# A change to a kernel

A Trainium2 kernel in raw Bass. Each change is traced through the code before it is run; then its result is given, and at the end why.

## The inputs

From the reference program:

~~~python
D_MODEL = 1024
BATCH = 1
SEQ = 256
DEPTH = 1
HEAD_DIM = 64
GRID_W = 64
NA_HEADS = 8
NA_WIN_ROWS = 8
NA_WIN_COLS = 16
NA_QCOL_BLOCK = 16
NA_KCOL_BLOCK = NA_QCOL_BLOCK + NA_WIN_COLS
DIL_CONFIGS = ((128, 1), (512, 4), (2048, 16))
DIL_HEADS_PER_GROUP = 4
DIL_N_GROUPS = len(DIL_CONFIGS)
DIL_QBLOCK = 64
ROT_DIM = HEAD_DIM // 4
ROPE_THETA = 500000.0
NA_WIDTH = NA_HEADS * HEAD_DIM
DIL_WIDTH = DIL_N_GROUPS * DIL_HEADS_PER_GROUP * HEAD_DIM
DIL_OUT_WIDTH = DIL_HEADS_PER_GROUP * HEAD_DIM
IN_WIDTH = 3 * NA_WIDTH + 3 * DIL_WIDTH + 2 * D_MODEL
PEER_HEADS = 8
PEER_NKEYS = 128
PEER_NEXPERTS = PEER_NKEYS * PEER_NKEYS
PEER_QDIM = 256
PEER_TOPK = 16
PEER_CHUNK = 256
PLE_DIM = 256
RMS_EPS = 1e-6
CHUNK = 64
Q_BLOCK = 128
MIX_WIDTH = D_MODEL
POOL_WIDTH = MIX_WIDTH // 2
POOL_WINDOWS = (2, 4, 8, 16)
POOL_GROUPS = len(POOL_WINDOWS)
POOL_GROUP_DIM = POOL_WIDTH // POOL_GROUPS
ATTN_WIDTH = MIX_WIDTH - POOL_WIDTH
DIFF_HEAD_DIM = 64
D_FF = 2816
EPS = 1e-6
def setup_inputs(seed=0):
    out = dict(first_inputs(seed))
    for name, value in second_inputs(seed + 1).items():
        if name != "x":
            out[name + "_2"] = value
    return out
def setup_inputs(seed=0):
    import zlib
    import numpy as np
    out = dict(_drawn_inputs(seed))
    spreads = {}
    factors = {'qk_norm_na': 3.072,
     'qk_norm_dil': 3.832,
     'norm_ple': 5.058,
     'lambda_q1_2': 2.919,
     'conv_b_2': 5.147,
     'pool_scale_2': 2.752,
     'attn_norm_g_2': 3.005,
     'norm_ffn_g_2': 3.534}
    for name, (base, spread) in spreads.items():
        noise = np.random.default_rng([zlib.crc32(name.encode()), seed]).standard_normal(out[name].shape)
        drawn = base * np.exp(spread * noise) if base else spread * noise
        out[name] = jnp.asarray(drawn.astype(out[name].dtype))
    for name, factor in factors.items():
        out[name] = (out[name] * factor).astype(out[name].dtype)
    return out
~~~

## The kernel

This version passes the check below. Parts that the changes do not touch are left out, as marked.

~~~python
import math
from contextlib import ExitStack
import numpy as np
import concourse.bass as bass
from concourse import mybir
T = 256
NEG = -1.0e30
ROT_D = 16
NE = 128
TG = 32
W = T - TG
GROUPS = 128 // TG
NRAW = 4
NSPL = 3
# ... lines 15 to 45 left out
DENSE = (("w_in", 8, 30), ("wbna", 4, 8), ("gd", 8, 8), ("wbdil", 2, 8), ("gn", 8, 8), ("wout", 8, 8), ("wq", 8, 16),
         ("wple", 2, 8), ("wpg", 8, 8), ("w_in2", 8, 16), ("wo2", 8, 8), ("wup", 8, 44), ("wdn", 22, 8))
SLOT0 = {}
_at = 0
for _n, _k, _m in DENSE:
    SLOT0[_n] = _at
    _at += _k * _m // 8
NDENSE = _at
def load_order():
    order = [("D", i) for i in range(SLOT0["wple"])]
    order += [("U", u) for u in range(NE)] + [("V", v) for v in range(NE)]
    order += [("D", i) for i in range(SLOT0["wple"], NDENSE)]
    return order
NSLOT = len(load_order())
EXPERT = SLOT0["wple"]
AFTER = EXPERT + 2 * NE
# ... lines 62 to 72 stand in the diff
    while u < ROUTED:
        if u == ROUTED - 2:
            yield "turn", 0
        yield "u", u
# ... lines 77 to 83 left out
    while u < NE:
        if u >= NE - 4:
# ... lines 86 to 89 left out
    for j in range(NE):
        while ahead < min(j + 4, NE):
            yield "a", ahead
            ahead += 1
        if j == NE // 2:
# ... lines 95 to 98 left out
def first_steps():
    yield from (("pair", 0), ("lin", 2), ("qs", 0), ("qs", 1), ("lin", 3), ("qs", 2), ("lin", 4), ("qs", 3),
# ... lines 101 to 136 left out
    yield from ((n, kk) for n in range(2) for kk in range(21))
    yield from ((0, 21), (1, 21))
    yield from ((n, kk) for n in range(2, 8) for kk in range(22))
# ... lines 140 to 161 left out
    def up(self, name, *keys, by=1):
        self.n[name] = self.n.get(name, 0) + by
        for k in keys:
            self.value[k] = (name, self.n[name])
        return self.sem(name), by
    def at(self, *key):
        if self.dry and key not in self.value:
            return None, 0
        name, n = self.value[key]
        return self.sem(name), n
# ... lines 172 to 174 left out
    def then_inc(self, *a):
        return self
# ... lines 177 to 184 left out
    def wait_ge(self, sem, v):
        if v > 0 and self.seen.get(id(sem), 0) < v:
            self.seen[id(sem)] = v
            self.e.wait_ge(sem, v)
def build(nc, A):
# ... lines 190 to 200 left out
    with ctx:
        K = Count(lambda name: ctx.enter_context(nc.semaphore(name)))
        up, at, place = K.up, K.at, K.place
# ... lines 204 to 206 left out
            def take(self, name, w, dt=f32):
                return self.ctx.enter_context(nc.sbuf_tensor(name, [128, w], dt))[:, :]
# ... lines 209 to 231 left out
        PS = ctx.enter_context(nc.psum_tensor("PS", [128, 4096], f32))
        XT = XTt.rearrange("p (c t) -> p c t", c=8)
        HF = HFt.rearrange("p (c t) -> p c t", c=8)
        HS = HSt.rearrange("p (s c t) -> p s c t", s=2, c=8)
# ... lines 236 to 304 left out
        pS = PLr.rearrange("p (s c t) -> p s c t", s=2, c=2)
# ... lines 306 to 314 left out
        pg = ar.take("pg", 2048).rearrange("p (c t) -> p c t", c=8)
# ... lines 316 to 335 left out
        HX = (HS, HXa, HS, HXb, HXb)
# ... lines 337 to 340 left out
        ub = [ar.take(f"ub{i}", 512) for i in range(3)]
        ar.close()
        def bank(i, w=512):
# ... lines 344 to 349 stand in the diff
            if name in COLS:
                return col(name, 0, COLS[name][1])
            return CC[:, C0[name][0]:C0[name][0] + C0[name][1]]
        def raw(n):
            return RAW[:, (n % NRAW) * 1024:(n % NRAW + 1) * 1024]
        def spl(n):
            at_ = (n % NSPL) * 2048
# ... lines 357 to 360 left out
        RINGS = {"lin": (0, 1), "lin1": (0, 1, 2), "scr1": (3, 4, 5), "pv": (6,), "dtr": (2, 7, 3), "dsc": (4, 5, 3),
# ... lines 362 to 366 left out
                 "ple": (2, 3, 5, 6), "pg": (0, 1, 4)}
# ... lines 368 to 370 left out
        GAINS = ("nmix", "nffn", "nple", "nmix2", "nffn2", "nfin")
# ... lines 372 to 383 left out
        def run(gen):
            for _ in gen:
                pass
        PLAIN = 22
        def walk(cur, nch, kch, split, evac, half=False, pair=False):
            for n in range(nch):
                for _ in range(kch):
                    cur[1] += 1
                    if cur[1] % 8 == 0:
                        if not (pair and n == 1):
                            split(cur[0] + NSPL)
                        if pair and n == 0:
                            split(cur[0] + NSPL + 1)
                        cur[0] += 1
                if half and n % 2 == 0:
                    continue
                evac(n)
                yield
# ... lines 402 to 407 left out
        def walk_down(cur, split, evac, done=()):
# ... lines 409 to 415 left out
        def nothing(*_):
# ... lines 417 to 465 left out
        def pe_program(e):
            w = Once(e)
            used, turn, cur = {7: None}, {}, [0, 0]
            def take(ring, *key):
                banks = RINGS[ring]
                i = turn.get(ring, 0)
                turn[ring] = i + 1
                b = banks[i % len(banks)]
                if b in used:
                    w.wait_ge(*at("ev", *used[b]))
                used[b], place[key] = key, b
                return bank(b)
            def mm(out, l, r, start=True, stop=True, skip=False):
                return e.matmul(out, l, r, start=start, stop=stop, skip_group_check=skip)
            def mm3(out, l, r, start, stop, skip=False):
                mm(out, l[0], r[0], start, False, skip)
                mm(out, l[0], r[1], False, False, skip)
                return mm(out, l[1], r[0], False, stop, skip)
            def slot(d=0):
                w.wait_ge(*at("lo", cur[0] + d))
                hi, lo = spl(cur[0] + d)
                return hi.rearrange("p (b m) -> p b m", b=8), lo.rearrange("p (b m) -> p b m", b=8)
            def two_slots(tag, rhs, key, ring, half=False, mid={}, order=range(8)):
# ... lines 489 to 491 left out
                for i, kk in enumerate(order):
# ... lines 493 to 495 left out
                    for n, (hi, lo) in enumerate(ws):
                        t = mm3(o[n], (hi[:, kk, :], lo[:, kk, :]), rhs(kk), i == 0 and not (half and n),
                                i == 7 and not (half and n == 0), half)
                        if i == 7:
                            keys = [("full", tag, 0 if half else n)] * (n or not half)
# ... lines 501 to 503 left out
            def linear(tag, nch, kch, rhs, key, ring="lin", half=False, n0=0, pair=False, mid={}):
                hi = lo = ps = None
                if pair:
                    two_slots(tag, rhs, key, ring, half, mid)
                    yield
                    if not half:
                        yield
                    n0 = 2
                for n in range(n0, nch):
                    if not half or n % 2 == 0:
                        ps = take(ring, tag, n // 2 if half else n)
                    o = ps[:, (n % 2) * 256:(n % 2) * 256 + 256] if half else ps[:, 0:256]
                    for kk in range(kch):
                        b = cur[1] % 8
                        if b == 0:
                            hi, lo = slot()
                        w.wait_ge(*at(*key(kk)))
                        t = mm3(o, (hi[:, b, :], lo[:, b, :]), rhs(kk), kk == 0, kk == kch - 1)
                        cur[1] += 1
                        last = kk == kch - 1 and (not half or n % 2 == 1)
                        if b == 7 or last:
                            keys = [("used", cur[0])] * (b == 7) + [("full", tag, n // 2 if half else n)] * last
                            t.then_inc(*up("pe_linear", *keys))
                        if b == 7:
                            cur[0] += 1
                    if half and n % 2 == 0:
                        continue
                    yield
            def rhs_h(kk):
                return HS[:, 0, kk, :], HS[:, 1, kk, :]
            def rhs_x(j):
                return lambda kk: (HX[j][:, 0, kk, :], HX[j][:, 1, kk, :])
            def x_of(j):
                return lambda kk: ("xlo", j, kk)
            def h_of(j):
                return lambda kk: ("hlo", j, kk)
            def norm_total(j):
                w.wait_ge(*at("sqsum", j))
                w.wait_ge(*at(*(("bank7", j) if j else ("cols",))))
                mm(bank(7 if j else 5)[:, 0:256], con("o1024").to_broadcast([128, 128]), HF[:, 0, :]).then_inc(
                    *up("pe_norm", ("sums", j, 7)))
# ... lines 545 to 550 left out
            acc = {}
            used[5] = ("tot",)
            def nat(tag, ring, X, key, j):
                pair, half = j // 2, j % 2
# ... lines 555 to 557 left out
                hi, lo = slot()
                for b in range(4):
                    kk = 4 * half + b
# ... lines 561 to 585 left out
            for what, i in first_steps():
# ... lines 587 to 603 left out
                elif what == "ft":
                    lo, n = ((8, 8), (28, 12))[i]
# ... lines 606 to 689 left out
            run(linear("out", 8, 8, lambda kk: (mrg[:, 0, kk, :], mrg[:, 1, kk, :]), lambda kk: ("merged", kk), "out",
                       pair=True))
            gq = linear("q", 16, 8, rhs_x(1), x_of(1), "lin4", pair=True)
            for n in range(17):
# ... lines 694 to 696 left out
                if n % 4 == 0 and n:
                    for a in range(2):
                        ps = take("scr", "sc", n // 4 - 1, a)
                        w.wait_ge(*at("keys"))
# ... lines 701 to 705 left out
            for what, i in peer_steps():
                if what == "u":
                    hi, lo = slot()
# ... lines 709 to 716 left out
                    t.then_inc(*up("pe_expert", ("used", cur[0]), ("full", "u", i)))
# ... lines 718 to 737 left out
                elif what == "v":
                    parts_v = [slot()]
                    w.wait_ge(*at("apart", i))
                    if i == NE - 2:
# ... lines 742 to 745 left out
                    if i == NE - 1:
# ... lines 747 to 750 left out
                    for c in (0, 1, 4, 5, 7, 6, 2, 3) if i == 0 else range(8):
                        o = bank(VB[c])
                        if i == 0:
                            w.wait_ge(*(at("ev", *used[VB[c]]) if VB[c] != 7 else at("std", 1)))
                        for v, (hi, lo) in zip(vs, parts_v):
                            s = asp[v % 4]
                            mm(o.rearrange("p (s t) -> p s t", s=2)[:, :, 0:W], hi[:, c, :],
                               s.rearrange("p (s t) -> p s t", s=2)[:, :, 0:W], v == 0, False, True)
                            t = mm(o[:, 0:W], lo[:, c, :], s[:, 0:W], False, v == NE - 1, True)
                        if i == NE - 1:
                            t.then_inc(*up("pe_expert", ("vsum", c), *[("used", cur[0]), ("used", cur[0] - 1), ("v", i)] * (c == 7)))
                    if i < NE - 1:
                        t.then_inc(*up("pe_expert", ("used", cur[0]), ("v", i)))
                    cur[0] += 1
# ... lines 765 to 771 stand in the diff
                w.wait_ge(*at("c2"))
                w.wait_ge(*at("ev", "nat", 2 + g // 2, 1))
                m = c2[:, C2["mean"][0] + 384 * g:C2["mean"][0] + 384 * g + 384]
                c = (g % 2) * 128 + 256 * (g // 2)
# ... lines 776 to 778 left out
            def pool_map(g):
                ps = take("mean" if g < 2 else "mean2", "pl", g)
                w.wait_ge(*at("poolw"))
                w.wait_ge(*at("ev", "mean", g))
                mm(ps[:, 0:256], poolw[:, g, :], dT[:, g, :]).then_inc(*up("pe_pool", ("full", "pl", g)))
            for what, i in second_steps():
                if what == "lin":
                    next(gq)
                    if i == 0:
                        norm_total(3)
# ... lines 789 to 794 left out
                elif what == "sc":
                    ps = [take("scr3", "ds", 2 * i + j // 2, j % 2) for j in range(4)]
                    w.wait_ge(*at("rotated2", 2 * i + 1))
                    for half in range(2):
                        for lo, hi, q in ((0, 128, 0), (128, 384, 128)):
# ... lines 800 to 804 left out
                elif what == "dt":
                    if i == 0:
                        used.pop(7)
                        w.wait_ge(*at("bank7", "o"))
# ... lines 809 to 855 left out
            for b, (n, kk) in enumerate(down_blocks()):
                if b % 8 == 0:
                    hi, lo = slot()
# ... lines 859 to 879 left out
        def act_program(e):
            w = Once(e)
            cur = [0, 0]
            def split(n):
                if n >= NSLOT:
                    return
                w.wait_ge(*at("raw", n))
                if n >= NSPL:
                    w.wait_ge(*at("used", n - NSPL))
                e.activation(spl(n)[0], raw(n), ACT.Copy).then_inc(*up("act_high", ("hi", n)))
# ... lines 890 to 892 left out
            def square(j, c):
                w.wait_ge(*at("xt", j, c))
                e.activation(HF[:, c, :], XT[:, c, :], ACT.Square).then_inc(*up("act_square", ("sq", j, c)))
            def gained(j, c):
                w.wait_ge(*at("xt", j, c))
                w.wait_ge(*at("cols"))
                e.activation(HX[j][:, 0, c, :], XT[:, c, :], ACT.Copy, scale=col(GAINS[j], c)).then_inc(
                    *up("act_norm", ("xhi", j, c)))
# ... lines 901 to 953 left out
            for what, i in first_steps():
# ... lines 955 to 969 left out
                elif what == "stat":
                    lo, hi = ((0, 16), (16, 40))[i]
# ... lines 972 to 1015 left out
                elif what == "gn":
# ... lines 1017 to 1024 left out
                    e.activation(mrg[:, 0, i, :], ps, ACT.Copy).then_inc(*up("act_high", ("mhi", i)))
                    if i == 7:
                        warm(ACT.Sqrt)
            def square_x(j):
                def f(n):
                    if n == 0 and j > 1:
                        warm(ACT.Sqrt)
                    if j < 5:
                        if n == 0:
                            w.wait_ge(*at(*(("ev", "bdl", 7) if j == 1 else ("ev", "nat", 3, 1))))
                        if n < 7:
                            ps = psum("out" if j == 1 else "wo", n)[:, 0:256]
                            w.wait_ge(*at("xnew", j, n))
                            e.activation(HX[j][:, 0, n, :], ps, ACT.Copy, scale=col(GAINS[j], n)).then_inc(
                                *up("act_norm", ("xhi", j, n)))
                            e.activation(XT[:, n, :], ps, ACT.Copy).then_inc(*up("act_x", ("xt", j, n)))
                            e.activation(HF[:, n, :], ps, ACT.Square).then_inc(*up("act_square", ("sq", j, n)))
# ... lines 1042 to 1044 left out
                    if j == 5:
                        e.activation(fin[:, n, :], XT[:, n, :], ACT.Copy, scale=col("nfin", n)).then_inc(
# ... lines 1047 to 1049 left out
            def q_first(n):
                if n == 0:
                    std(1)
                if n < 8:
                    if n == 0:
                        w.wait_ge(*at("used", SLOT0["wout"] - 1))
                    normed(1, n)
            gq = walk(cur, 16, 8, split, q_first, pair=True)
            for n in range(17):
                next(gq, None)
                if n % 4 == 0 and n:
                    for a in range(2):
                        c4 = n // 4 - 1
                        w.wait_ge(*at("full", "sc", c4, a))
                        e.activation(Ssc[:, a, 4 * c4:4 * c4 + 4, :],
                                     psum("sc", c4, a).rearrange("p (c n) -> p c n", c=4),
                                     ACT.Copy).then_inc(*up("act_copy", ("ev", "sc", c4, a)))
# ... lines 1067 to 1076 left out
            def weighed(m):
                w.wait_ge(*at("marks", m))
                w.wait_ge(*at("ev", "t3", 1))
                for j in range(4):
                    q = e.activation(oh[m % 2][:, 1, j, :], oh[m % 2][:, 1, j, :], ACT.Copy,
                                     scale=T3f[:, 2, 4 * m + j:4 * m + j + 1])
                q.then_inc(*up("act_weigh", ("weighed", m)))
            for what, i in peer_steps():
# ... lines 1085 to 1091 stand in the diff
                        gelu(i)
                    else:
                        if i >= ROUTED + 2:
                            w.wait_ge(*at("usum", i - 2))
# ... lines 1096 to 1101 stand in the diff
                    if i == 6:
                        w.wait_ge(*at("hn", 1, 7))
                        e.activation(copies.rearrange("p c (g t) -> p c g t", g=GROUPS),
                                     HF[:, :, W:T].unsqueeze(2).to_broadcast([128, 8, GROUPS, TG]),
                                     ACT.Copy).then_inc(*up("act_copy", ("copies",)))
                    if i in (9, 10):
                        w.wait_ge(*at("full", "xrow", i - 9))
                        e.activation(xrow[:, 512 * (i - 9):512 * (i - 9) + 512], psum("xrow", i - 9),
                                     ACT.Copy).then_inc(*up("act_copy", ("ev", "xrow", i - 9)))
                elif what == "a":
                    w.wait_ge(*at("gated4", W // 4 - 1))
                    w.wait_ge(*at("ev", "u", i))
                    if i >= 4:
                        w.wait_ge(*at("v", i - 4))
                    e.activation(asp[i % 4][:, 0:W], GB[:, i, :], ACT.Copy).then_inc(*up("act_part", ("ahi", i)))
# ... lines 1117 to 1122 stand in the diff
                    if i - 1 in beside:
                        j = beside[i - 1]
                        w.wait_ge(*at("dot", j))
                        e.activation(hrow[:, j:j + 1], hrow[:, j:j + 1], ACT.Gelu).then_inc(*up("act_row", ("hgelu", j)))
                        w.wait_ge(*at("hgelu", j))
                        e.activation(hrow[:, j:j + 1], hrow[:, j:j + 1], ACT.Copy,
                                     scale=grow[:, j:j + 1]).then_inc(*up("act_row", ("hrow", j)))
                    if i == NE - 8:
                        warm(ACT.Sqrt)
                    if i == NE - 16:
# ... lines 1133 to 1135 left out
                elif what == "g":
# ... lines 1137 to 1140 left out
                    e.activation(GB[:, n:NE, 4 * i:4 * i + 4],
                                 psum("g", i).rearrange("p (t i) -> p i t", t=4)[:, n:NE, :],
                                 ACT.Copy).then_inc(*up("act_gates", ("stored", i)))
                    if i + 1 < W // 4:
                        weighed(i + 1)
# ... lines 1146 to 1161 stand in the diff
                if n < 8:
# ... lines 1163 to 1175 stand in the diff
            def mean(g):
                w.wait_ge(*at("full", "mean", g))
                e.activation(dT[:, g, :], psum("mean", g)[:, 0:256], ACT.Copy).then_inc(*up("act_copy", ("ev", "mean", g)))
            def pool_high(g):
                w.wait_ge(*at("full", "pl", g))
                e.activation(mixT[:, 0, g, :], psum("pl", g)[:, 0:256], ACT.Copy, scale=col("psc", g)).then_inc(
                    *up("act_high", ("plhi", g)))
            def head_high(h):
                w.wait_ge(*at("headed", h))
                e.activation(mixT[:, 0, 4 + h, :], psum("rs2", h)[:, 0:256], ACT.Copy).then_inc(*up("act_high", ("mixhi", h)))
            segs = ((0, 128), (128, 384))
            for what, i in second_steps():
                if what == "lin":
                    step()
                    if i == 0:
                        std(3, ("bank7", "o"))
# ... lines 1192 to 1194 left out
                elif what == "rT":
                    w.wait_ge(*at("full", "rT"))
                    e.activation(rT, psum("rT")[:, 0:2], ACT.Copy).then_inc(*up("act_copy", ("ev", "rT")))
                elif what == "exp":
# ... lines 1199 to 1201 left out
                    for k, (lo, hi) in enumerate(segs):
# ... lines 1203 to 1209 left out
                elif what == "dt":
# ... lines 1211 to 1213 left out
                    e.activation(sb3[i % 2], psum("dt", i)[:, 0:384], ACT.Copy).then_inc(*up("act_copy", ("ev", "dt", i)))
# ... lines 1215 to 1218 left out
                elif what == "pv":
                    w.wait_ge(*at("full", "dp", i))
                    e.activation(osb[:, i, :], psum("dp", i)[:, 0:256], ACT.Copy).then_inc(*up("act_copy", ("osb", i)))
                    e.activation(osq[i], psum("dp", i)[:, 0:256], ACT.Square).then_inc(
# ... lines 1223 to 1225 left out
                elif what == "heads":
                    w.wait_ge(*at("rs2a"))
                    w.wait_ge(*at("eps"))
                    e.activation(rs2[:, 3], rs2[:, 2], ACT.Sqrt, bias=SM[:, 63:64]).then_inc(*up("act_norm", ("rs2b",)))
# ... lines 1230 to 1240 left out
            def up_evac(n):
# ... lines 1242 to 1260 left out
                e.activation(actT[:, 0, f, :], uv[:, 0, :], ACT.Copy).then_inc(*up("act_conv", ("acthi", f)))
# ... lines 1262 to 1274 left out
            e.activation(rsF[:, 0:2], bank(7)[:, 0:2], ACT.Sqrt, bias=SM[:, 63:64]).then_inc(*up("act_norm", ("std", 5)))
        def dve_program(e):
            w = Once(e)
            cur = [0, 0]
            def split(n):
                if n < NSLOT and low_on_dve(n):
                    hi, lo = spl(n)
                    w.wait_ge(*at("hi", n))
                    e.tensor_tensor(lo, raw(n), hi.bitcast(f32), ALU.subtract).then_inc(*up("dve_low", ("lo", n)))
            def low_of(hi, lo, x, *keys):
                return e.tensor_tensor(lo, x, hi.bitcast(f32), ALU.subtract).then_inc(*up("dve_part", *keys))
            def parts(hi, lo, x, *keys):
                e.tensor_copy(hi, x).then_inc(*up("dve_part", ("phi", *keys[0])))
                w.wait_ge(*at("phi", *keys[0]))
                return low_of(hi, lo, x, *keys)
            def rstd(j):
                w.wait_ge(*at("std", j))
                e.reciprocal(RS, RS).then_inc(*up("dve_norm", ("rstd", j)))
                w.wait_ge(*at("rstd", j))
            def normed(j, c):
                e.scalar_tensor_tensor(HF[:, c, :], XT[:, c, :], col(GAINS[j], c), RS, ALU.mult,
                                       ALU.mult).then_inc(*up("dve_norm", ("hn", j, c)))
            def low(j, c):
                w.wait_ge(*at("hhi", j, c))
                e.tensor_tensor(HS[:, 1, c, :], HF[:, c, :], HS[:, 0, c, :].bitcast(f32),
                                ALU.subtract).then_inc(*up("dve_norm", ("hlo", j, c)))
            def gained(j, c):
                w.wait_ge(*at("xhi", j, c))
# ... lines 1303 to 1320 stand in the diff
                e.tensor_tensor(dst, psum(tag, n)[:, 0:256], RS, ALU.mult).then_inc(
                    *up("dve_scaled", ("ev", tag, n)))
            e.memset(SM[:, 62:63], 0.0).then_inc(*up("dve_set", ("zero",)))
            e.memset(SM[:, 63:64], RMS_EPS).then_inc(*up("dve_set", ("eps",)))
            for c in range(4):
                gained(0, c)
            split(1)
            for c in range(4, 8):
                gained(0, c)
            def step():
                split(cur[0] + NSPL)
# ... lines 1332 to 1358 left out
            for what, i in first_steps():
# ... lines 1360 to 1362 left out
                elif what in ("lin", "va", "vd", "sp"):
                    step()
                    if what == "lin" and i < 6:
                        c = 2 * i - 3
                        e.tensor_tensor(HF[:, c, :], XT[:, c, :], XT[:, c, :], ALU.mult).then_inc(
# ... lines 1368 to 1370 left out
                elif what == "tot":
                    rstd(0)
                    e.tensor_tensor(lm[:, 0:1], col("lam", 0), col("lam", 1), ALU.mult).then_inc(*up("dve_lam", ("lam1",)))
                    e.tensor_tensor(lm[:, 1:2], col("lam", 2), col("lam", 3), ALU.mult).then_inc(*up("dve_lam", ("lam2",)))
# ... lines 1375 to 1379 left out
                elif what == "stat":
                    lo, mid, hi = ((0, 8, 16), (16, 28, 40))[i]
                    w.wait_ge(*at("sd", i))
                    e.reciprocal(rsq[:, :, lo:hi], sd[:, :, lo:hi]).then_inc(*up("dve_qk", ("rsq", i)))
# ... lines 1384 to 1493 left out
                        e.tensor_tensor(ps, ps, XT[:, n, :], ALU.add).then_inc(*up("dve_x", ("xnew", j, n)))
# ... lines 1495 to 1647 left out
            def angles():
# ... lines 1649 to 1661 left out
                for k, (dst, quarter) in enumerate(((sinr, 0.0), (cosr, 0.25))):
                    e.tensor_scalar(kq, ang, 1.0 / two_pi, quarter, ALU.mult, ALU.add).then_inc(*up("dve_angle", ("kq0", k)))
                    yield
                    w.wait_ge(*at("kq0", k))
                    e.tensor_scalar(kq, kq, magic, None, ALU.add).then_inc(*up("dve_angle", ("kq1", k)))
                    yield
                    w.wait_ge(*at("kq1", k))
                    e.tensor_scalar(kq, kq, magic, None, ALU.subtract).then_inc(*up("dve_angle", ("kq2", k)))
                    yield
                    w.wait_ge(*at("kq2", k))
                    e.scalar_tensor_tensor(dst, kq, -p1, ang, ALU.mult, ALU.add).then_inc(*up("dve_angle", ("kq3", k)))
                    yield
                    w.wait_ge(*at("kq3", k))
                    e.scalar_tensor_tensor(dst, kq, -p2, dst, ALU.mult, ALU.add).then_inc(*up("dve_angle", ("kq4", k)))
                    yield
                    w.wait_ge(*at("kq4", k))
                    e.scalar_tensor_tensor(dst, kq, -p3, dst, ALU.mult, ALU.add).then_inc(*up("dve_angle", ("kq5", k)))
                    yield
                    w.wait_ge(*at("kq5", k))
                    if quarter:
                        e.tensor_scalar(dst, dst, math.pi / 2, None, ALU.add).then_inc(*up("dve_angle", ("kq6", k)))
# ... lines 1683 to 1687 left out
            for _ in range(4):
                next(routing)
            for what, i in peer_steps():
                if what == "turn":
                    run(routing)
# ... lines 1693 to 1697 left out
                    w.wait_ge(*at("ev", "t3", 1))
                    w.wait_ge(*at("full", "xrow", 1))
                    marks(0)
                    w.wait_ge(*at("selected"))
# ... lines 1702 to 1708 stand in the diff
                    if i >= ROUTED:
                        ps = psum("u", i)[:, 0:W]
                        w.wait_ge(*at("ulow", i))
                        e.tensor_tensor(ps, ps, ulow[i % 2], ALU.add).then_inc(*up("dve_sum", ("usum", i)))
# ... lines 1713 to 1721 stand in the diff
                    if i in beside:
                        j = beside[i]
                        w.wait_ge(*at("urow", j))
                        w.wait_ge(*at("ev", "xrow", 1))
# ... lines 1726 to 1728 left out
                    if i - 2 in beside:
# ... lines 1730 to 1734 left out
                        else:
                            w.wait_ge(*at("yrow", j - 1))
                            t = e.scalar_tensor_tensor(yrow, vrow[j % 2], hrow[:, j:j + 1], yrow, ALU.mult, ALU.add)
                        t.then_inc(*up("dve_row", ("yrow", j)))
                    if i >= NE // 2:
                        next(turning, None)
# ... lines 1741 to 1748 left out
                elif what == "late":
                    w.wait_ge(*at("p"))
                    parts(PLr[:, 0:512], PLr[:, 512:1024], pF, ("psplit",))
            def expert_sum(c):
                o = bank(VB[c])
                w.wait_ge(*at("vsum", c))
                e.tensor_tensor(XT[:, c, :], XT[:, c, :], o[:, 0:256], ALU.add).then_inc(*up("dve_x", ("xhalf", c)))
# ... lines 1756 to 1776 stand in the diff
                if n < 8:
                    w.wait_ge(*at("full", "pg", n))
                    e.tensor_tensor(pg[:, n, :], psum("pg", n)[:, 0:256], RS, ALU.mult).then_inc(
# ... lines 1780 to 1802 stand in the diff
                if what == "lin" and i == 0:
                    step()
                    rstd(3)
                    rp = bank(7)[:, 256:512]
# ... lines 1807 to 1816 left out
                elif what == "rp":
# ... lines 1818 to 1828 left out
                    for j, op in enumerate((ALU.subtract, ALU.add)):
                        e.tensor_tensor(qk2[:, 2 * i + j, :], rm[:, j, :], ps[:, 1 - j, :], op).then_inc(
                            *up("dve_rotate", *[("rotated2", i), ("ev", "qk2", i)] * j))
                elif what == "sc":
                    w.wait_ge(*at("c2"))
                    for h in (2 * i, 2 * i + 1):
                        sv = sb2[h].rearrange("p (n w) -> p n w", n=2)
                        for n in range(2):
                            w.wait_ge(*at("full", "ds", h, n))
                            e.scalar_tensor_tensor(sv[:, n, :], psum("ds", h, n)[:, 0:384], SC, mdf, ALU.mult,
                                                   ALU.add).then_inc(*up("dve_soft", ("ev", "ds", h, n)))
# ... lines 1840 to 1844 left out
                elif what == "soft":
# ... lines 1846 to 1854 left out
                    for k, (lo, hi) in enumerate(segs):
                        e.scalar_tensor_tensor(sv[:, 0, lo:hi], sv[:, 1, lo:hi], b[:, 10 + k:11 + k], sv[:, 0, lo:hi],
                                               ALU.mult, ALU.add).then_inc(*up("dve_soft", *[("diff", i)] * k))
# ... lines 1858 to 1888 left out
                e.scalar_tensor_tensor(mixT[:, 1, g, :], psum("pl", g)[:, 0:256], col("psc", g),
                                       mixT[:, 0, g, :].bitcast(f32), ALU.mult, ALU.subtract).then_inc(
                    *up("dve_part", ("mix", g), ("ev", "pl", g)))
# ... lines 1892 to 1895 left out
            for f in range(22):
# ... lines 1897 to 1916 left out
                for j in range(2):
                    c = f + 22 * j
                    e.scalar_tensor_tensor(uv[:, j, 1:256], pv[:, j, 0:255], col("cw1", c), uv[:, j, 1:256], ALU.mult,
                                           ALU.add).then_inc(*up("dve_conv", ("conv1", f, j)))
                    w.wait_ge(*at("conv1", f, j))
                    e.scalar_tensor_tensor(uv[:, j, 2:256], pv[:, j, 0:254], col("cw0", c), uv[:, j, 2:256], ALU.mult,
                                           ALU.add).then_inc(*up("dve_conv", ("conv", f, j), *[("ev", "up", f)] * j))
# ... lines 1924 to 1929 left out
            e.reciprocal(rsF[:, 2:4], rsF[:, 0:2]).then_inc(*up("dve_norm", ("rsF",)))
# ... lines 1931 to 1936 left out
        def pool_program(e):
            w = Once(e)
            cur = [0, 0]
            def split(n):
                if n < NSLOT and not low_on_dve(n):
                    hi, lo = spl(n)
                    w.wait_ge(*at("hi", n))
                    e.tensor_tensor(lo, raw(n), hi.bitcast(f32), ALU.subtract).then_inc(*up("pool_low", ("lo", n)))
            for n in range(NSPL):
                split(n)
            def biased(h):
# ... lines 1948 to 1950 left out
                e.tensor_tensor(b, b, c1v["mna"].unsqueeze(1).to_broadcast([128, 6, 64]), ALU.add).then_inc(
                    *up("pool_bias", ("biased", h)))
            for what, i in first_steps():
                if what in ("pair", "lin", "va", "sp", "vd", "bna", "gd", "bdl", "gn"):
                    for _ in range(2 if what == "pair" else 1):
                        split(cur[0] + NSPL)
# ... lines 1957 to 1962 left out
            run(walk(cur, 8, 8, split, nothing, pair=True))
            run(walk(cur, 16, 8, split, nothing, pair=True))
# ... lines 1965 to 1973 left out
            for what, i in peer_steps():
                if what in "uv":
                    split(cur[0] + NSPL)
                    cur[0] += 1
                if (what, i) == ("u", ROUTED + 12):
                    w.wait_ge(*at("erow"))
                    gather(0)
                if (what, i) == ("v", 0):
# ... lines 1982 to 1988 stand in the diff
            def up_normed(n):
                f = n // 2
                if f < 8:
                    w.wait_ge(*at("rstd", 4))
                    e.tensor_tensor(HF[:, f, :], XT[:, f, :], RS, ALU.mult).then_inc(*up("pool_norm", ("xr", f)))
                    w.wait_ge(*at("xr", f))
                    e.tensor_scalar(HF[:, f, :], HF[:, f, :], col(GAINS[4], f), None, ALU.mult).then_inc(
                        *up("pool_norm", ("hn", 4, f)))
                if 2 <= f < 10:
                    w.wait_ge(*at("hhi", 4, f - 2))
                    e.tensor_tensor(HS[:, 1, f - 2, :], HF[:, f - 2, :], HS[:, 0, f - 2, :].bitcast(f32),
                                    ALU.subtract).then_inc(*up("pool_norm", ("hlo", 4, f - 2)))
            run(walk(cur, 44, 8, split, up_normed, True))
            walk_down(cur, split, nothing)
# ... lines 2003 to 2023 left out
def _blocks(w, order=None, wide=(), blocks=None):
# ... lines 2025 to 2028 left out
    if wide:
        b = b.copy()
        for c in wide:
            pair = b[c:c + 2].transpose(1, 0, 2, 3).reshape(2, k // 128, 128, 128).copy()
# ... lines 2033 to 2089 left out
def _layout(i):
# ... lines 2091 to 2093 left out
    up = f("w_up_2")[0]
    o = [j for k in range(22) for j in (k, k + 22)]
    qk = np.arange(512, 1536).reshape(2, 2, 4, 2, 32).transpose(1, 0, 3, 2, 4).reshape(-1)
    w_in2 = f("w_in_2")[0][:, np.concatenate([qk, np.arange(1536, 2048), np.arange(512)])]
# ... lines 2098 to 2155 left out
~~~

## The check

Each version is built for the chip and then run in the instruction-level simulator with its race detector on. The run must end, and the outputs must be finite and agree with the reference within bounds. A version can fail by a data race, a semaphore race, a deadlock, NaN or inf, wrong values, a read of memory that it has not written, or a refusal by the build. The simulator fills memory that was never written with NaN and refuses most reads of bytes that still belong to an earlier tile.

## Change 1, to the kernel above

~~~diff
--- before.py
+++ after.py
@@ -62,11 +62,11 @@
 DOWN = SLOT0["wdn"] + 2 * NE
 def low_on_dve(n):
     if EXPERT + LISTED <= n < AFTER + 4:
-        return True
+        return n != AFTER + 2
     if n < EXPERT:
         return n in (1, 3, 5, 7, 9, 11, SLOT0["wout"] + 1, SLOT0["wout"] + 3, SLOT0["wq"] + 1, SLOT0["wq"] + 3)
     if AFTER <= n < SLOT0["wo2"] + 2 * NE:
-        return n in (AFTER + 5, *(SLOT0["w_in2"] + 2 * NE + i for i in (1, 2, 3, 4)))
+        return n in (AFTER + 6, *(SLOT0["w_in2"] + 2 * NE + i for i in (1, 2, 3, 4)))
     return n % 2 == 1 and n >= AFTER
 def peer_steps():
     u = 0
@@ -344,6 +344,8 @@
             return PS[:, 512 * i:512 * i + w]
         def psum(*key):
             return bank(place.get(key, 0))
+        def ple_half(c):
+            return psum("ple", c // 2)[:, (c % 2) * 256:(c % 2) * 256 + 256]
         def col(name, i=0, w=1):
             return CL[:, COLS[name][0] + i:COLS[name][0] + i + w]
         def con(name):
@@ -765,7 +767,10 @@
             for c in range(7):
                 used[VB[c]] = ("acc", c)
             run(linear("ple", 8, 2, lambda kk: (pS[:, 0, kk, :], pS[:, 1, kk, :]), lambda kk: ("psplit",), "ple", True))
-            run(linear("pg", 8, 8, rhs_x(2), x_of(2), "pg", pair=True, mid={6: lambda: norm_total(2)}))
+            pgate = linear("pg", 8, 8, rhs_x(2), x_of(2), "pg", pair=True)
+            next(pgate)
+            norm_total(2)
+            run(pgate)
             gq = linear("qk2", 8, 8, rhs_x(3), x_of(3), "qk", True, pair=True)
             def mean(g):
                 ps = take("mean" if g < 2 else "mean2", "mean", g)
@@ -1085,7 +1090,8 @@
                 if what == "u":
                     if i == ROUTED - 1:
                         weighed(0)
-                    split(cur[0] + NSPL)
+                    if i < NE - 6:
+                        split(cur[0] + NSPL)
                     cur[0] += 1
                     w.wait_ge(*at("full", "u", i))
                     if i < ROUTED:
@@ -1096,6 +1102,8 @@
                         e.activation(ulow[i % 2], psum("u", i)[:, 256:256 + W], ACT.Copy).then_inc(*up("act_copy", ("ulow", i)))
                         if i > ROUTED:
                             gelu(i - 1)
+                    if NE - 6 <= i < NE - 1:
+                        split(cur[0] - 1 + NSPL)
                     if i == ROUTED - 12:
                         w.wait_ge(*at("shifted"))
                         e.activation(sel[:, 2], sel[:, 2], ACT.Exp).then_inc(*up("act_exp", ("expg",)))
@@ -1117,6 +1125,7 @@
                 elif what == "v":
                     if i == 0:
                         gelu(NE - 1)
+                        split(cur[0] - 1 + NSPL)
                     if i < NE - 2:
                         split(cur[0] + NSPL)
                     cur[0] += 1
@@ -1146,16 +1155,17 @@
             w.wait_ge(*at("used", EXPERT + NE - 1))
             for c in range(4):
                 gained(2, c)
+                square(2, c)
             split(AFTER + 1)
             split(AFTER + 2)
+            gained(2, 4)
+            gained(2, 5)
+            fl = walk(cur, 8, 2, split, nothing)
+            for c in range(4):
+                next(fl)
+            for c in (6, 7):
+                gained(2, c)
             for c in range(4, 8):
-                gained(2, c)
-            fl = walk(cur, 8, 2, split, nothing)
-            for c in range(8):
-                next(fl)
-                if c >= 3:
-                    square(2, c - 3)
-            for c in range(5, 8):
                 square(2, c)
             run(fl)
             def pgate(n):
@@ -1163,13 +1173,18 @@
                     w.wait_ge(*at("pgs", n))
                     e.activation(pg[:, n, :], pg[:, n, :], ACT.Sigmoid).then_inc(*up("act_copy", ("sig", n)))
                 if n:
-                    gained(3, n - 1)
-                    square(3, n - 1)
+                    c = n - 1
+                    w.wait_ge(*at("xnew", 3, c))
+                    e.activation(HX[3][:, 0, c, :], ple_half(c), ACT.Copy, scale=col(GAINS[3], c)).then_inc(
+                        *up("act_norm", ("xhi", 3, c)))
+                    e.activation(XT[:, c, :], ple_half(c), ACT.Copy).then_inc(*up("act_x", ("xt", 3, c)))
+                    e.activation(HF[:, c, :], ple_half(c), ACT.Square).then_inc(*up("act_square", ("sq", 3, c)))
                 if n == 8:
                     warm(ACT.Sqrt)
+            split(AFTER + 5)
             std(2, ("bank7", 3))
             warm(ACT.Sigmoid)
-            run(walk(cur, 8, 8, split, pgate, pair=True))
+            run(walk(cur, 8, 8, lambda n: split(n) if n != AFTER + 5 else None, pgate, pair=True))
             pgate(8)
             def by_token2(pair):
                 by_token("nat", pair, (v2 if pair < 2 else pN)[:, :, (pair % 2) * 256:(pair % 2) * 256 + 256], rT, "ev", "rT")
@@ -1303,18 +1318,18 @@
                 w.wait_ge(*at("cols"))
                 e.scalar_tensor_tensor(HX[j][:, 1, c, :], XT[:, c, :], col(GAINS[j], c), HX[j][:, 0, c, :].bitcast(f32),
                                        ALU.mult, ALU.subtract).then_inc(*up("dve_norm", ("xlo", j, c)))
-            def sum_up(j, c):
+            def sum_up(j, c, *keys):
                 last = 7 if j < 5 else 6
                 acc = bank(7 if j else 5)[:, 256:512]
                 w.wait_ge(*at("sq", j, c))
-                if c == 0:
-                    if j:
-                        w.wait_ge(*at("bank7", j))
-                    e.tensor_copy(acc, HF[:, 0, :]).then_inc(*up("dve_norm", ("acc", j, 0)))
-                else:
+                if c == 1 and j:
+                    w.wait_ge(*at("bank7", j))
+                if c > 1:
                     w.wait_ge(*at("acc", j, c - 1))
-                    e.tensor_tensor(acc if c < last else HF[:, 0, :], acc, HF[:, c, :], ALU.add).then_inc(
-                        *up("dve_norm", ("acc", j, c) if c < last else ("sqsum", j)))
+                if c:
+                    e.tensor_tensor(acc if c < last else HF[:, 0, :], acc if c > 1 else HF[:, 0, :], HF[:, c, :],
+                                    ALU.add).then_inc(
+                        *up("dve_norm", ("acc", j, c) if c < last else ("sqsum", j), *keys))
             def scaled(tag, n, dst, j):
                 w.wait_ge(*at("full", tag, n))
                 w.wait_ge(*at("rstd", j))
@@ -1702,7 +1717,8 @@
                     chosen()
                     marks(1)
                 elif what == "u":
-                    split(cur[0] + NSPL)
+                    if i < NE - 6:
+                        split(cur[0] + NSPL)
                     cur[0] += 1
                     if i >= LISTED - NSPL and (i - LISTED + NSPL) % 3 != 1:
                         next(routing, None)
@@ -1713,9 +1729,12 @@
                         gated_u(i - 1)
                         if gates_before(i) == W // 4 > gates_before(i - 1):
                             gated(W // 4 - 1)
+                        if NE - 6 <= i < NE - 1:
+                            split(cur[0] - 1 + NSPL)
                 elif what == "v":
                     if i == 0:
                         gated_u(NE - 1)
+                        split(cur[0] - 1 + NSPL)
                     if i < NE - 2:
                         split(cur[0] + NSPL)
                     cur[0] += 1
@@ -1756,21 +1775,17 @@
                 w.wait_ge(*at("xhalf", c))
                 e.tensor_tensor(XT[:, c, 0:W], XT[:, c, 0:W], o[:, 256:256 + W], ALU.add).then_inc(
                     *up("dve_x", ("xt", 2, c), ("ev", "acc", c), *[("bank7", 2)] * (c == 7)))
-            for c in range(4):
+            for c in range(7):
                 expert_sum(c)
             split(AFTER + 1)
+            expert_sum(7)
             gained(2, 0)
-            for c in range(4, 8):
-                expert_sum(c)
             gained(2, 1)
-            split(AFTER + 2)
-            gained(2, 2)
             split(AFTER + 3)
-            for c in range(3, 8):
+            for c in range(2, 8):
                 gained(2, c)
             for c in range(8):
                 sum_up(2, c)
-            split(AFTER + 4)
             cur[0] += 2
             cur[1] += 16
             def pg_add(n):
@@ -1780,23 +1795,28 @@
                         *up("dve_x", ("pgs", n), ("ev", "pg", n)))
                 if n:
                     c = n - 1
-                    pl = psum("ple", c // 2)[:, (c % 2) * 256:(c % 2) * 256 + 256]
+                    pl = ple_half(c)
                     w.wait_ge(*at("sig", c))
                     w.wait_ge(*at("full", "ple", c // 2))
                     e.tensor_tensor(pl, pl, pg[:, c, :], ALU.mult).then_inc(*up("dve_x", ("pgw", c)))
                     w.wait_ge(*at("pgw", c))
-                    e.tensor_tensor(XT[:, c, :], XT[:, c, :], pl, ALU.add).then_inc(
-                        *up("dve_x", ("xt", 3, c), *[("ev", "ple", c // 2)] * (c % 2)))
+                    e.tensor_tensor(pl, pl, XT[:, c, :], ALU.add).then_inc(*up("dve_x", ("xnew", 3, c)))
                 if n > 1:
-                    gained(3, n - 2)
+                    low3(n - 2)
                 if n > 2:
-                    sum_up(3, n - 3)
+                    sum3(n - 3)
+            def low3(c):
+                w.wait_ge(*at("xhi", 3, c))
+                e.scalar_tensor_tensor(HX[3][:, 1, c, :], ple_half(c), col(GAINS[3], c), HX[3][:, 0, c, :].bitcast(f32),
+                                       ALU.mult, ALU.subtract).then_inc(*up("dve_norm", ("xlo", 3, c)))
+            def sum3(c):
+                sum_up(3, c, *[("ev", "ple", c // 2)] * (c % 2))
             rstd(2)
             walk_late(cur, lambda n: split(n) if n < SLOT0["w_in2"] + 2 * NE + 2 else None, pg_add)
             pg_add(8)
-            gained(3, 7)
-            sum_up(3, 6)
-            sum_up(3, 7)
+            low3(7)
+            sum3(6)
+            sum3(7)
             split(SLOT0["w_in2"] + 2 * NE + 2)
             segs = ((0, 128), (128, 384))
             for what, i in second_steps():
@@ -1982,7 +2002,10 @@
                     w.wait_ge(*at("used", EXPERT + NE - 1))
                     for j in range(1, TG):
                         gather(j)
-            run(walk(cur, 8, 2, split, nothing))
+            w.wait_ge(*at("xlo", 2, 7))
+            split(AFTER + 4)
+            cur[0] += 2
+            cur[1] += 16
             run(walk(cur, 8, 8, split, nothing, pair=True))
             run(walk(cur, 16, 8, split, nothing, pair=True))
             run(walk(cur, 8, 8, split, nothing, pair=True))
~~~

### Trace

1. Hunks in diff order.
 - `low_on_dve`: the low half of slot AFTER+2 moves to the Pool engine, AFTER+5 to Pool, AFTER+6 to DVE.
 - `ple_half(c)`: a view of 256 columns, two per `ple` bank.
 - PE: `norm_total(2)` moves from `mid` to after the first two `pg` slots.
 - ACT `u`/`v`: splits for the last u steps come later.
 - ACT after the experts: gains, squares and splits are reordered, and AFTER+5 is split before `std(2)`.
 - ACT `pgate`: xhi, XT and the square for j=3 come from PSUM.
 - DVE `sum_up`: the first copy goes, and extra keys are accepted.
 - DVE `u`/`v`: same delayed splits.
 - DVE: `expert_sum` order, `pg_add`, `low3` and `sum3`.
 - Pool: the 8x2 walk becomes one split after `xlo 2 7`.

2. Slot numbers. From DENSE, wple starts at 76, so EXPERT=76 and AFTER=76+256=332. wple holds AFTER and AFTER+1; wpg holds AFTER+2 to AFTER+9; w_in2 starts at AFTER+10.

3. Are all slots still split once on ACT? At u step i the slot is 79+i. For i<122 it is split first; for 122 to 126, `split(cur[0] - 1 + NSPL)` after the increment names the same 79+i. Step 127's slot, 206, is split at v step 0 with cur=204. Then v steps 0 to 125 split 207 to 332. AFTER+1 and AFTER+2 follow; `fl` with cur=332 splits 335 at n=3 and 336 at n=7. AFTER+5 is explicit. The pair walk from AFTER+2 calls AFTER+5 (suppressed), AFTER+6, then AFTER+7 onwards. Complete, no duplicate.

4. Low halves. DVE does AFTER at v step 125, then AFTER+1 and AFTER+3 explicitly. The old DVE `split(AFTER + 4)` was a no-op, as that slot belonged to Pool. Pool's v loop has no limit, so step 127 calls `split(334)`, which is AFTER+2 and now Pool's. AFTER+4 is explicit, and AFTER+5 comes from Pool's next walk. AFTER+6 falls to `walk_late`, whose body is left out.

5. Could the late u splits block? PE at u i+3 needs slot 79+i. ACT now waits `full u i` and passes the gelu of i-1 before splitting. Of ACT's work in these u steps, DVE's `gated_u(i-1)` needs only that gelu, and PE's i+1 and i+2 have slots already. No cycle appears. At v 0, slot 206 is needed only by v 2.

6. Could the tail deadlock? DVE runs `expert_sum` 0 to 6, then waits for hi AFTER+1. ACT reaches it after `xt 2` of 0 to 3. ACT's AFTER+3 needs `used` AFTER, which needs lo AFTER and the `acc` evacuations of banks from c in 0 to 6; none needs lo AFTER+1. ACT's `gained(2, 6)` and `gained(2, 7)` need `expert_sum(7)`, which follows DVE's AFTER+1. ACT's AFTER+5 waits `used` AFTER+2, raised by `two_slots`, which needs xlo of j=2 and lo AFTER+2 and AFTER+3. All precede `std(2)`, and `norm_total(2)` follows `two_slots` on PE. Pool's wait for `xlo 2 7` depends on nothing Pool does afterwards. The chain is acyclic.

7. `sum_up`. The c=0 call still waits `sq` 0; c=1 waits `sq` 1 and, for nonzero j, `bank7`, then writes `acc` from HF[0]+HF[1]. Its inputs are both SBUF and its fp32 output is PSUM, which is legal. Later trips read one PSUM and one SBUF input and wait `acc` c-1. HF[0] is overwritten only at the end of that chain. The vanished key `("acc", j, 0)` has no printed reader.

8. Data at j=3. DVE makes `ple_half(c)` the new residual and raises `xnew`. ACT then writes HX[3], XT and HF. DVE read XT[c] before `xnew`, so that overwrite is ordered. `low3` waits `xhi`. `sum3` waits `sq`, and raises `ev ple` on odd c only after the square of that half. On bytes alone, nothing here is unordered.

9. Are the banks ordered too? `ple_half` is `psum("ple", c // 2)[:, (c % 2) * 256:...]`, so c=0 and c=1 lie in one bank, all four quadrants. The first trips follow.
 - DVE `pg_add(1)`: multiplies and adds half 0, then raises `xnew 3 0`.
 - ACT `pgate(1)`: writes `sig 1`, then waits `xnew 3 0`, then runs three activations reading half 0.
 - DVE `pg_add(2)`: raises `pgs 2`, waits `sig 1` and `full ple 0`, then runs `e.tensor_tensor(pl, pl, pg[:, c, :], ALU.mult)` on half 1.

10. Does any wait hold DVE's write until ACT's three reads of half 0 are done? `sig 1` is issued before them on ACT, so it does not. `xhi 3 0` is awaited in `low3(0)`, after both half-1 operations. `sq 3 0` is awaited only in `sum3(0)`, in `pg_add(3)`. ACT in turn needs only `xnew 3 0` for these reads, and that has been raised. DVE's read-write of half 1 and ACT's reads of half 0 are therefore unordered in one bank.

11. The Trainium skill's PSUM page says disjoint columns do not help: two different engines in one bank and quadrant at once collide, even reading, and must be guarded by bank. The printed code honours that elsewhere: at j=3 DVE's accumulator at `bank(7)[:, 256:512]` waits `bank7` although PE and ACT use columns 0 to 255 there.

12. Repeats. A middle trip, c=4 and c=5, has the same shape: `sig 5` lets DVE rewrite half 1 while ACT reads half 0. So has the last pair: `sig 7` precedes ACT's reads for c=6, and of ACT's keys `pg_add(8)` waits only `sig 7` before its multiply. `low3(c)` also reads the bank after `xhi`, while ACT's XT copy and Square of the same half may still be reading. The old code had only DVE on these banks at this stage, and ACT worked from XT in SBUF.

13. Weighing. Splits, semaphore keys and data values close on the printed lines, with `walk_late` unseen. What remains is the shared `ple` bank: ACT reads an even half while DVE rewrites the odd half, with no order, four times. It is met first in the second `pg_add` round. The forecast is a PSUM bank conflict reported as a race; the doubt is how finely the detector treats disjoint columns of one bank.

Verdict before the run: it fails with a data race (chance of passing: 36 in 100).

### Result

The version failed with a data race.

~~~text
PsumBankConflict: PSUM bank conflict (core 0): Activation READ(PS) and the earlier DVE WRITE(PS) both use PSUM bank 2, partitions 0-31, and nothing orders them: the earlier instruction is DVE instruction #1327 and engine Activation is only synchronized with DVE instructions through #1324.
Prior Instruction I-16137 : DVE TensorTensor wait:S[s_act_copy]>=143 out=[dt.float32@PS_set+1280:[[4096, 128], [1, 256]]] in=[dt.float32@PS_set+1280:[[4096, 128], [1, 256]], dt.float32@pg_set+256:[[2048, 128], [1, 256]]] op=AluOpType.mult  update:S[s_dve_x]++1
Current Instruction I-12853 : ACT Activation wait:S[s_dve_x]>=28 out=[dt.float32r@HXb_set:[[4096, 128], [1, 256]]] in=[dt.float32@PS_set+1024:[[4096, 128], [1, 256]], 0, dt.float32@CL_set+24:[[246, 128], [1, 1]], 0] func=ActivationFunctionType.Copy  update:S[s_act_norm]++1
~~~

## Trying a fix

Steps 9, 10 and 12 found it: ACT's `xhi 3 0` reads PS+1024 while DVE #1327 writes PS+1280, both bank 2; `s_act_copy>=143` is `sig 1`. Odd halves must wait for the even half's `sq`; `low3`, the same slip, must read `XT` after `xt`.

~~~diff
--- before.py
+++ after.py
@@ -1797,4 +1797,6 @@
                     c = n - 1
                     pl = ple_half(c)
+                    if c % 2:
+                        w.wait_ge(*at("sq", 3, c - 1))
                     w.wait_ge(*at("sig", c))
                     w.wait_ge(*at("full", "ple", c // 2))
@@ -1808,5 +1810,6 @@
             def low3(c):
                 w.wait_ge(*at("xhi", 3, c))
-                e.scalar_tensor_tensor(HX[3][:, 1, c, :], ple_half(c), col(GAINS[3], c), HX[3][:, 0, c, :].bitcast(f32),
+                w.wait_ge(*at("xt", 3, c))
+                e.scalar_tensor_tensor(HX[3][:, 1, c, :], XT[:, c, :], col(GAINS[3], c), HX[3][:, 0, c, :].bitcast(f32),
                                        ALU.mult, ALU.subtract).then_inc(*up("dve_norm", ("xlo", 3, c)))
             def sum3(c):
~~~

ACT's Square is the last of its three reads, so its `sq` holds back DVE's odd half. After `xnew` of an odd half, DVE no longer touches that bank, since `low3` reads the same fp32 values from SBUF. No cycle appears: `pgate(n - 1)` needs only what `pg_add(n - 1)` raised, and `pgs n` is raised before the new wait. The remaining risk is a later fault that this one hid, in left-out lines such as `walk_late`. Chance of passing: 86 in 100.

The patched version passed the check.

The pass confirms that the new waits order the `ple` banks and close no cycle; the patched version was not run on a chip. The patch cures the fault. It gives up ACT's reads of an even half overlapping DVE's multiply of the odd one, and `low3`'s read from PSUM. No run tested the `low3` hunk alone. The forecast's "`pgs n` is raised before the new wait" fails at n = 8, where none is raised or needed.

## Why change 1 failed

The rule is the checker's, and the Trainium skill's PSUM page agrees: engines are kept apart by bank and quadrant, not by column. Before change 1, ACT read XT in SBUF and only DVE used these banks at this stage.

A chip would be harmed where the two overlap: the page measured colliding reads mostly wrong, though a write colliding only with a read landed intact (this kernel there: not run).

The trace in hindsight. Steps 9 and 10 decided it. Step 12's second fault, `low3` reading after `xhi`, is gone from the patched version, which reads XT after `xt`. The trace did not name a further pair that this also removes: `low3(0)` followed `xnew 3 1`, so it could read half 0 while ACT read half 1.

Step 5's "needs only that gelu" rests on the unprinted `gated_u`, and step 6 on unprinted `two_slots` lines and the `VB` map. Step 6 is also wrong that `gained(2, 6)` needs `expert_sum(7)`: it waits `xt 2 6`, which `expert_sum(6)` raises; only `gained(2, 7)` needs `expert_sum(7)`. The result settles step 13's doubt: the checker goes by bank and partitions, not columns.

To carry over. When a change gives a second engine reads of a PSUM tile, check each wait against every access by another engine to the same bank and quadrant, reads included: a key raised before that engine's reads protects neither the same half nor the neighbouring one.
